# A change to a kernel

A Trainium2 kernel in raw Bass. Each change is traced through the code before it is run; then its result is given, and at the end why.

## The inputs

From the reference program:

~~~python
D_MODEL = 1024
BATCH = 1
SEQ = 256
DEPTH = 2
HEAD_DIM = 64
H_GDN = (3 * D_MODEL) // (8 * HEAD_DIM)
H_MOBA = D_MODEL // (4 * HEAD_DIM)
H_MLSTM = D_MODEL // HEAD_DIM - H_GDN - H_MOBA
W_GDN = H_GDN * HEAD_DIM
W_MOBA = H_MOBA * HEAD_DIM
W_MLSTM = H_MLSTM * HEAD_DIM
MIX_WIDTH = W_GDN + W_MOBA + W_MLSTM
CONV_WIDTH = 4
GDN_CHUNK = 64
MLSTM_CHUNK = 64
MOBA_BLOCK = 256
MOBA_TOPK = 3
MOBA_Q_BLOCK = 128
D_FF = 2816
N_SUB = 3
ALPHA = (2 * DEPTH) ** 0.25
BETA_INIT = (8 * DEPTH) ** -0.25
ADA_INIT = 0.1
LN_EPS = 1e-5
NORM_EPS = 1e-6
IN_SIZES = [3 * W_GDN, H_GDN, H_GDN, W_GDN,
            3 * W_MOBA,
            2 * W_MLSTM, W_MLSTM, H_MLSTM, H_MLSTM, W_MLSTM]
IN_SPLITS = [int(s) for s in np.cumsum(IN_SIZES)[:-1]]
D_IN = int(sum(IN_SIZES))
GRID_W = 64
CTX_LEN = 256
N_MIXERS = 4
Q_BLOCK = 128
ROPE_BASE = 10000.0
EPS = 1e-6
F32 = jnp.float32
MLA_HEADS = 16
MLA_Q_RANK = 384
MLA_KV_RANK = 256
MLA_NOPE = 64
MLA_ROPE = 32
MLA_V = 64
GLA_HEADS = 4
def setup_inputs(seed=0):
    out = dict(first_inputs(seed))
    for name, value in second_inputs(seed + 1).items():
        if name != "x":
            out[name + "_2"] = value
    return out
def setup_inputs(seed=0):
    import zlib
    import numpy as np
    out = dict(_drawn_inputs(seed))
    spreads = {}
    factors = {'ada_b': 3.015,
     'gdn_norm': 8.0,
     'mlstm_i_bias': 8.0,
     'mlstm_norm': 7.971,
     'ada_b_2': 2.808,
     'norm_g_2': 2.798,
     'mla_q_norm_2': 8.0,
     'mla_w_uq_2': 3.043,
     'mla_kv_norm_2': 8.0,
     'gla_b_gf_2': 7.374,
     'gla_b_gb_2': 8.0,
     'gla_o_norm_2': 5.885}
    for name, (base, spread) in spreads.items():
        noise = np.random.default_rng([zlib.crc32(name.encode()), seed]).standard_normal(out[name].shape)
        drawn = base * np.exp(spread * noise) if base else spread * noise
        out[name] = __import__('jax').numpy.asarray(drawn.astype(out[name].dtype))
    for name, factor in factors.items():
        out[name] = (out[name] * factor).astype(out[name].dtype)
    return out
~~~

## The kernel

This version passes the check below. Parts that the changes do not touch are left out, as marked.

~~~python
from contextlib import ExitStack
import numpy as np
import concourse.bass as bass
from concourse import mybir
ALU = mybir.AluOpType
ACT = mybir.ActivationFunctionType
AX = mybir.AxisListType
F32 = mybir.dt.float32
F32R = mybir.dt.float32r
P = 128
T = 256
D = 1024
# ... lines 13 to 45 left out
for _name, _n in [("c", 8), ("c2", 16), ("ada_b", 144), ("ada_b2", 48), ("ln_g", 48), ("ln_b", 48),
# ... lines 47 to 64 left out
        self.semaphore, self.found, self.count = semaphore, found, 0
# ... lines 66 to 70 left out
def build(nc, stream, cols_in, tab_in, wg_in, xt_in, ct_in, out, marks):
    found, order = {}, []
    with ExitStack() as ctx:
# ... lines 74 to 92 left out
        mod = sb("mod", [P, 2, 48])
# ... lines 94 to 104 left out
        PS = ctx.enter_context(nc.psum_tensor("ps", [P, 8, 512], F32))
        tensor_done, scalar_done = sem("tensor_done"), sem("scalar_done")
        vector_done, gpsimd_done = sem("vector_done"), sem("gpsimd_done")
# ... lines 108 to 113 left out
        def step(*key):
            return marks[key][1] if marks else 1
# ... lines 116 to 121 left out
        def bank(b, lo=0, hi=512):
            return PS[:, b, lo:hi]
# ... lines 124 to 127 left out
        def table(name, lo=0, n=None):
            a, m = TAB[name]
            return tab[:, a + lo:a + lo + (m - lo if n is None else n)]
        def col(name, i=0, n=1):
            a, _ = COLS[name]
            return cols[:, a + i:a + i + n]
        def tiles(ap, n):
            return ap.rearrange("p (t n) -> p t n", n=n)
        def over(ap, k):
            return ap.unsqueeze(1).to_broadcast([ap.shape[0], k, ap.shape[1]])
        def each(ap, n):
            return ap.unsqueeze(2).to_broadcast([ap.shape[0], ap.shape[1], n])
# ... lines 140 to 203 left out
        a_b = [[tiles(W(9216 + 1024 * (2 * d + s), 1024), 256) for s in range(2)] for d in range(2)]
        a_u, a_ab = [W(13312, 2048), W(18944, 2048)], [W(15360, 2048), W(20992, 2048)]
        a_r = W(17408, 512)
        a_c, a_cm = W(17408, 512), W(23040, 512)
        a_at = tiles(W(17920, 1024), 128)
        a_ato = [W(512 * d, 512) for d in range(2)]
        a_st = tiles(W(5120, 2048), 256)
        a_qd = [a_b[d][0] for d in range(2)]
        a_kq = W(1024, 2048)
        a_e = [W(13312 + 2048 * i, 2048) for i in range(2)]
        a_kd, a_kdt = [W(18944 + 1024 * d, 1024) for d in range(2)], [W(20992 + 1024 * d, 1024) for d in range(2)]
        a_o, a_sq = W(13312, 2048), W(15360, 2048)
        a_y = tiles(W(7168, 2048), 256)
        a_rs = tab[:, TAB["neg_t"][0]:TAB["neg_t"][0] + 1024]
        a_end, a_tot = small[:, 40:44], small[:, 44:48]
        def tree_bank(li):
# ... lines 220 to 225 stand in the diff
            return GATE + p // 2 if m in SPLIT_MODS and p % 2 and p < 8 else None
        def is_late(m, ch):
            return m in SPLIT_MODS and ch >= GATE
        def by_rows(m, ch):
            return m == 0 and ch < GATE
# ... lines 231 to 237 stand in the diff
            if is_late(m, ch):
                return tiles(W(7168, 512), 256)
# ... lines 240 to 248 stand in the diff
            if in_slot(m, ch):
                return ring[:, found["chunk_no", "ada", m, ch][1] % RING, 0:256]
            return mod_acc(m, ch)[:, 2 * i]
        def mod_prod(m, ch):
            return ring[:, found["chunk_no", "ada", m, ch][1] % RING, :]
        block = ctx.enter_context(nc.Block())
        @block.tensor
        def _(eng):
            done = Steps(tensor_done, found)
            last = [None]
            held = [None]
            def mm(o, l, r, start, stop, free=False):
                last[0] = nc.tensor.matmul(o, l, r, start=start, stop=stop, skip_group_check=free)
            def turn(o, i, k=128):
                last[0] = nc.tensor.transpose(o, i, ident[0:k, 0:k])
# ... lines 264 to 285 left out
            def leave(*tag):
                found[("chunk_no",) + tag] = ("", len(order))
                order.append(tag)
            def mod_cols(m, ch):
                eng.wait_ge(*step_of("modsum", m, ch))
                n = 1 if m < 6 else 2
                if ch == 0 and m:
                    eng.wait_ge(vector_done, step("mod", m - 1))
                late = 32 if is_late(m, ch) else 0
                for t in range(2):
                    for i in range(n):
                        c = (2 * ch + t) * n + i + late
                        mm(bank(7, c, c + 1), mod_sum(m, ch, i)[:, P * t:P * t + P], ones[:, 0:1], True, True)
                last[0].then_inc(tensor_done, 1)
                done.named("modcol", m, ch)
                if in_slot(m, ch):
                    found["chunk", found["chunk_no", "ada", m, ch][1]] = found["modcol", m, ch]
                if ch == 11:
                    found["modps", m] = found["modcol", m, ch]
            def ffn(l, f):
# ... lines 306 to 312 left out
                for p in range(12):
                    if p < FT // 2:
                        for j in (2 * p, 2 * p + 1):
# ... lines 316 to 341 left out
                            if j % 2 == 0 and late_ada(m, p):
                                leave("ada", m, late_ada(m, p))
                    if p >= 1:
# ... lines 345 to 352 left out
                        if p < FT // 2:
                            for i in range(2):
                                eng.wait_ge(vector_done, step("h", m, 2 * p - 2 + i))
                                for t in range(KT):
                                    down(i, t)
                        else:
                            for t in range(KT):
                                for i in range(2):
                                    if t == 0:
                                        eng.wait_ge(vector_done, step("h", m, 2 * p - 2 + i))
                                    down(i, t)
                                if t % 2 and t < KT - 1:
                                    last[0].then_inc(tensor_done, 1)
                                    done.named("accb", m, t // 2)
                        j = 2 * p - 1
# ... lines 368 to 378 stand in the diff
                    eng.wait_ge(scalar_done, step("sqc"))
                    for t in range(KT):
                        mm(bank(6, 0, 256), ones, sq_c[:, t], t == 0, t == KT - 1)
                    last[0].then_inc(tensor_done, 1)
                    done.named("ms2c")
                for t in range(KT):
                    eng.wait_ge(vector_done, step("res", m, t))
# ... lines 386 to 392 stand in the diff
                    mm(bank(5, 0, 256), ones, tiles(ff_sq, 256)[:, t], t == 0, t == KT - 1)
                last[0].then_inc(tensor_done, 1)
                done.named("var", m)
            def mixer(l):
                m = 3 * l + 1
                at = {"n": 0, "slot": 0}
                def head(ap, h, c=None):
                    a = ap[64 * (h % 2):64 * (h % 2) + 64, h // 2, :]
                    return a if c is None else a[:, P * c:P * c + P]
                def half(o, h):
                    return o[64 * (h % 2):64 * (h % 2) + 64, :]
                def project(o, w, ch, t, first=False):
                    for k in range(KT):
                        if first:
                            eng.wait_ge(*step_of("xmt", m, k))
# ... lines 408 to 411 left out
                def weights(i, ch):
                    w = tiles(take("win", l, ch), 256)
                    if i in MIXER_ADA:
                        leave("ada", m + 1, MIXER_ADA[i])
                    return w
                held_w = [None, None]
                def part(name):
# ... lines 419 to 423 left out
                    if s in MOD_AT:
                        mod_cols(m + 1, MOD_AT[s])
                    elif s - 2 in MOD_AT and MOD_AT[s - 2] == GATE - 1:
                        eng.wait_ge(vector_done, step("mod", m + 1))
                    if kind == "p":
                        ch, t = [int(x) for x in what.split(".")]
                        if t == 0:
                            held_w[:] = [weights(6 + WIN_LATER.index(ch), ch), held[0]]
# ... lines 432 to 437 left out
                    elif kind == "q":
                        ch, o = int(what), beside(s, 256)
                        w = weights(6 + WIN_LATER.index(ch), ch)
# ... lines 441 to 464 left out
                    elif kind == "lm":
                        p = int(what)
                        for h in (2 * p, 2 * p + 1):
                            mm(half(beside(s, 256), h), each(ident[:, ROW_I + h:ROW_I + h + 1], 64)[:, 0, :], r_nm, True, True, free=True)
                    elif kind == "lb":
                        h = int(what)
                        mm(beside(s, 256), each(ident[:, ROW_I + h:ROW_I + h + 1], 128)[:, 0, :], r_max, True, True)
# ... lines 472 to 498 left out
                for i, ch in enumerate(WIN_FIRST):
# ... lines 500 to 504 left out
                    if i == 2:
                        mod_cols(m + 1, 0)
                    if i == 4:
# ... lines 508 to 514 left out
                        mod_cols(m + 1, 1)
# ... lines 516 to 533 left out
                for h in range(6):
                    mm(banks(1, 1536)[:, 256 * h:256 * h + 256], each(ident[0:32, h:h + 1], 128)[:, 0, :], r_cs[0:32, :], True, True)
# ... lines 536 to 617 left out
                def tt(h, c):
                    return g_tt[:, P * (2 * h + c):P * (2 * h + c) + P]
# ... lines 620 to 700 left out
            def mla():
                m = 6
                state = {}
                def unit(n, w, cs, first=True, named=True):
                    for k in range(KT):
                        if n == 0 and cs == CS:
                            eng.wait_ge(scalar_done, step("xc6", k))
                        if n == 0 and cs == XS:
                            eng.wait_ge(scalar_done, step("xx6", k))
                        o = bank(n % 6) if cs == slice(0, 512) else bank(n % 6, cs.start, cs.stop)
                        mm(o, w[:, k, P * (n % 2):P * (n % 2) + P], xa[:, k, cs], k == 0, k == KT - 1)
                def ended(n):
                    if n % 2:
                        release()
                        found["in2", m, n] = found["chunk", held[0]]
                    else:
                        last[0].then_inc(tensor_done, 1)
# ... lines 718 to 724 stand in the diff
                        for k in range(2):
                            at = 256 * (g % 2) + P * i
                            mm(b, w[:, k, at:at + P], cq[:, 3 + k, :], k == 0, k == 1)
                    else:
                        for t in range(2):
                            for k in range(2):
                                at = P * (2 * i - 4 + t)
                                mm(b[:, 256 * t:256 * t + 256], cq[:, 3 + k, at:at + P], w[:, k, 512 + 256 * (g % 2):768 + 256 * (g % 2)], k == 0, k == 1)
                    if g % 2 and i == 3:
                        held[0] = state["ukv_no"]
                        release()
                        found["kv", g, i] = found["chunk", held[0]]
                    else:
                        last[0].then_inc(tensor_done, 1)
                        done.named("kv", g, i)
                def next_keys(j):
# ... lines 741 to 812 left out
                for i in range(2):
                    w = tiles(take("mla_in", i), 256)
                    early.append((w, held[0]))
                    ada(i)
                    for n in (2 * i, 2 * i + 1):
                        unit(n, w, CS)
                    if i == 0:
                        for t in range(KT):
                            eng.wait_ge(*step_of("sqx", t // 4))
                            mm(bank(6, 256, 512), ones, sq_x[:, t], t == 0, t == KT - 1)
                        last[0].then_inc(tensor_done, 1)
                        done.named("ms2", m)
                for i in range(2):
                    w, held[0] = early[i]
                    for n in (2 * i, 2 * i + 1):
# ... lines 828 to 834 stand in the diff
                    if i < 6:
                        ada(i)
                    if i == 5:
                        next_keys(0)
                    for n in (2 * i, 2 * i + 1):
                        if n >= 6:
                            eng.wait_ge(*step_of("in2_read", m, n - 6))
                        unit(n, w, slice(0, 512))
                        held[0] = mine
                        ended(n)
                        if n == 5:
                            for t in range(3):
                                eng.wait_ge(scalar_done, step("cqsq", t))
                                mm(bank(6), ones, tiles(cq_sq, 512)[:, t], t == 0, t == 2)
                            last[0].then_inc(tensor_done, 1)
                            done.named("cqsum", 0)
                        if n == 6:
                            eng.wait_ge(vector_done, step("cqe", 0))
                            for t in range(3, 5):
                                eng.wait_ge(scalar_done, step("cqsq", t))
                                mm(bank(6), ones, tiles(cq_sq, 512)[:, t], t == 3, t == 4)
                            last[0].then_inc(tensor_done, 1)
                            done.named("cqsum", 1)
                        if n >= 10:
                            if n == 10:
                                eng.wait_ge(vector_done, step("cqe", 1))
                                eng.wait_ge(vector_done, step("cqn", m))
                            else:
# ... lines 863 to 869 stand in the diff
                for n in range(8, 14):
                    eng.wait_ge(*step_of("in2_read", m, n))
                eng.wait_ge(vector_done, step("mod", 7))
                eng.wait_ge(scalar_done, step("k_rope"))
                for h in range(MLA_H + 1):
                    if h < MLA_H:
                        scores(h)
                    if h:
                        turned(h - 1)
                    if h + 2 < MLA_H:
                        queries(h + 2)
                    if h and h % 2 == 0:
                        weighted(h // 2 - 1)
                    if h < 12:
                        if h == 4:
# ... lines 885 to 895 left out
                for ch in range(4):
                    no = take_both("wout2", 0, ch)
                    hi, lo = tiles(low[:, (no + 1) % RING, :], 256), tiles(low[:, no % RING, :], 256)
                    eng.wait_ge(vector_done, step("olow", ch))
                    for t in range(2):
                        n = 2 * ch + t
                        b = 2 + n % 4
                        if n >= 4:
                            eng.wait_ge(vector_done, step("res2", m, n - 4))
                        at = slice(P * t, P * t + P)
                        for k in range(KT):
                            if n == 0:
                                eng.wait_ge(vector_done, step("ol", k))
                            mm(bank(b), hi[:, k, at], heads_hi(k), k == 0, False, free=True)
                            mm(bank(b), lo[:, k, at], heads_hi(k), False, False, free=True)
                            mm(bank(b), hi[:, k, at], whi_xa[:, k, :], False, k == KT - 1, free=True)
                        if t == 0:
                            last[0].then_inc(tensor_done, 1)
# ... lines 914 to 921 stand in the diff
            def gla():
                m = 7
                at = {"u": 0}
                def where(u):
                    if u < 10:
                        return u % 6
                    if u < 18:
                        return (u - 10) % 4
                    return {18: 4, 19: 5, 20: 6, 21: 7, 22: 6, 23: 7, 24: 6}[u]
                def freed(u):
                    before = {18: 16, 19: 17, 20: 18, 21: 19, 22: 20, 23: 21, 24: 22}
                    return before.get(u, u - 6 if u < 10 else u - 4)
                def unit(cols_of, both, second):
                    u = at["u"]
                    b = where(u)
# ... lines 937 to 1096 left out
            for ch in range(GATE):
                w = tiles(take("ada", 0, ch), 256)
# ... lines 1099 to 1105 left out
                if ch:
                    mod_cols(0, ch - 1)
            mod_cols(0, GATE - 1)
# ... lines 1109 to 1118 left out
        def _(eng):
# ... lines 1120 to 1124 left out
            for n, tag in enumerate(order):
# ... lines 1126 to 1131 left out
                if n == GATE - 2:
                    eng.dma_start(res[:, :, XS], xt_in.rearrange("(k p) t -> p k t", p=P)).then_inc(tokens_in, 16)
                if n == GATE + 5:
# ... lines 1135 to 1147 left out
        def _(eng):
# ... lines 1149 to 1176 left out
            def modulate():
# ... lines 1178 to 1180 left out
                highs(m, res[:, :, XS], x[:, 0:8], mod[:, 0, 0:8], range(KT))
# ... lines 1182 to 1184 left out
            def context(half):
                x = tiles(aux[:, 0, 0:32], 2)
                md = tiles(mod[:, 0, :], 2)
# ... lines 1188 to 1241 left out
            def mixer(l):
# ... lines 1243 to 1312 left out
                act(rcoef[:, 0:1], col("row_log", l), ACT.Exp, "rco", m).then_inc(scalar_done, 1)
# ... lines 1314 to 1368 left out
            def mla():
# ... lines 1370 to 1376 left out
                md = tiles(mod[:, 0, :], 2)
# ... lines 1378 to 1448 left out
            def gla():
# ... lines 1450 to 1456 left out
                md = tiles(mod[:, 1, :], 2)
# ... lines 1458 to 1461 left out
                def biased(d):
                    eng.wait_ge(tensor_done, step("ga", d))
                    for t in range(4):
                        act(a_u[d][:, 512 * t:512 * t + 512], bank(4 + t), ACT.Identity, *(("gu", d) if t == 3 else ()),
                            bias=col("b_g", 4 * d + t)).then_inc(scalar_done, 1)
# ... lines 1467 to 1565 left out
            act(c_cols[:, :, 0], col("c", 0, 8), ACT.Silu).then_inc(scalar_done, 1)
            act(sc[:, 0:8], col("c", 0, 8), ACT.Silu).then_inc(scalar_done, 1)
            eng.wait_ge(scalar_done, done.count)
            act(sc[:, 8:24], col("c2", 0, 16), ACT.Silu, "sc").then_inc(scalar_done, 1)
# ... lines 1570 to 1577 left out
        def _(eng):
# ... lines 1579 to 1583 left out
            def tt(o, a, b, op, *key):
                return do(v.tensor_tensor(o, a, b, op), *key)
            def ts(o, a, s1, op0, s2=None, op1=None, *key):
                return do(v.tensor_scalar(o, a, s1, None, op0) if op1 is None else v.tensor_scalar(o, a, s1, s2, op0, op1), *key)
            def stt(o, a, s, b, op0, op1, *key):
                return do(v.scalar_tensor_tensor(out=o, in0=a, scalar=s, in1=b, op0=op0, op1=op1), *key)
            def copy(o, a, *key):
                return do(v.tensor_copy(o, a), *key)
            MUL, ADD, SUB = ALU.mult, ALU.add, ALU.subtract
            def mod_part(m, ch):
                vecs = [i for i in range(1 if m < 6 else 2) if i not in by_gpsimd(m, ch)]
                if not vecs:
                    return
                n = found["chunk_no", "ada", m, ch][1]
                w = tiles(ring[:, n % RING, :], 256)
                acc = mod_acc(m, ch)
# ... lines 1600 to 1606 stand in the diff
                        c = sc[:, k:k + 1] if m < 6 else sc[:, 8 + 2 * k + i:9 + 2 * k + i]
                        a = acc[:, 2 * i + k % 2, :]
                        if k < 2:
                            ts(a, w[:, k, :], c, MUL).then_inc(vector_done, 1)
                        else:
                            eng.wait_ge(vector_done, done.count + 1 - 2 * len(vecs))
                            stt(a, w[:, k, :], c, a, MUL, ADD, *(("modacc", m, ch) if k == KT - 1 and i == vecs[-1] else ())).then_inc(vector_done, 1)
                found["chunk", n] = found["modacc", m, ch]
                pair = acc.rearrange("p (v e) n -> p v e n", e=2)
                eng.wait_ge(vector_done, done.count)
# ... lines 1617 to 1629 stand in the diff
                if m >= 2:
                    eng.wait_ge(scalar_done, step("xm_a", m - 2))
                o = mod[:, m % 2, :]
                x = aux[:, m % 2, :]
                if m in SPLIT_MODS:
                    eng.wait_ge(vector_done, done.count)
                    tt(o[:, 0:16], bank(7, 0, 16), col("ada_b", 24 * m, 16), ADD, "mod", m).then_inc(vector_done, 1)
                    eng.wait_ge(vector_done, done.count)
                    ts(x[:, 0:8], o[:, 8:16], 1.0, ADD, None, None, "aux", m).then_inc(vector_done, 1)
                elif m < 6:
                    eng.wait_ge(vector_done, done.count)
                    tt(o[:, 0:24], bank(7, 0, 24), col("ada_b", 24 * m, 24), ADD, "mod", m).then_inc(vector_done, 1)
                    eng.wait_ge(vector_done, done.count)
                    ts(x[:, 0:8], o[:, 8:16], 1.0, ADD).then_inc(vector_done, 1)
                    if m % 3 == 1:
                        eng.wait_ge(vector_done, done.count)
                        ts(x[:, 8:16], o[:, 16:24], 1.0, ADD, None, None, "aux", m).then_inc(vector_done, 1)
                    else:
                        eng.wait_ge(vector_done, done.count)
# ... lines 1649 to 1655 stand in the diff
                    tt(tiles(x[:, 0:16], 2), tiles(x[:, 0:16], 2), each(col("norm_g", 8 * (m - 6), 8), 2), MUL, "aux", m).then_inc(vector_done, 1)
            def affine(o, i, scale, bias, kts, *key):
                eng.wait_ge(vector_done, done.count)
                for t in kts:
                    ts(o[:, t], i[:, t], scale[:, t:t + 1], MUL, bias[:, t:t + 1], ADD, *(key if t == kts[-1] else ())).then_inc(vector_done, 1)
                    if key:
                        found["xmt", key[1], t] = (vector_done.name, done.count)
            def lows(m, c):
                n = of_ffn(m // 3, (m % 3) // 2, c)
                eng.wait_ge(scalar_done, step("whole", m, c))
                tt(tiles(low[:, n % RING, :], 256), tiles(ring[:, n % RING, :], 256), whi(c).bitcast(F32), SUB, "low", m, c).then_inc(vector_done, 1)
            def low_tokens(m):
                for t in range(KT):
                    eng.wait_ge(scalar_done, step("xh", m, t))
                    if t == 0:
                        eng.wait_ge(vector_done, done.count)
                    tt(xlo[:, t, :], xa[:, t, XS], xhi[:, t, :].bitcast(F32), SUB, "xl", m, t).then_inc(vector_done, 1)
            def modulate():
                m, x = 0, aux[:, 0, :]
                affine(xa[:, :, XS], res[:, :, XS], x[:, 0:8], mod[:, 0, 0:8], range(KT), "xm_d", m)
# ... lines 1676 to 1682 left out
            def norm(m):
                g = aux[:, m % 2, 8:16]
                eng.wait_ge(tensor_done, step("accb", m, 0))
                if m in SPLIT_MODS:
                    gate(m)
# ... lines 1688 to 1706 left out
                if m < 5:
                    co = aux[:, (m + 1) % 2, :]
                    eng.wait_ge(vector_done, done.count)
                    tt(co[:, 16:24], col("ln_g", 8 * m, 8), co[:, 0:8], MUL).then_inc(vector_done, 1)
                    tt(co[:, 24:32], col("ln_b", 8 * m, 8), co[:, 0:8], MUL).then_inc(vector_done, 1)
                    eng.wait_ge(vector_done, done.count)
                    tt(co[:, 24:32], co[:, 24:32], mod[:, (m + 1) % 2, 0:8], ADD).then_inc(vector_done, 1)
# ... lines 1714 to 1732 left out
                else:
                    affine(res[:, :, XS], cen, col("ln_g", 40, 8), col("ln_b", 40, 8), range(4, 8))
                    eng.wait_ge(vector_done, done.count)
                    tt(sq_x[:, 4:8], res[:, 4:8, XS], res[:, 4:8, XS], MUL, "sqx", 1).then_inc(vector_done, 1)
                eng.wait_ge(scalar_done, step("normed", m))
            def ffn(l, f):
                m = 3 * l + 2 * f
                if m == 0:
                    modulate()
                for c, (kind, j) in enumerate(FFN_ORDER):
                    if kind == "w13":
                        eng.wait_ge(scalar_done, step("sil", m, j))
                        eng.wait_ge(vector_done, done.count)
                        tt(ff_h, ff_sil[j % 2], bank(4 + j % 3, 256, 512), MUL, "hf", m, j).then_inc(vector_done, 1)
                        if j >= 4:
                            eng.wait_ge(tensor_done, step("down", m, j - 4))
                        eng.wait_ge(vector_done, done.count)
                        copy(hhi[:, j % 4, :], ff_h).then_inc(vector_done, 1)
                        eng.wait_ge(vector_done, done.count)
                        tt(hlo[:, j % 4, :], ff_h, hhi[:, j % 4, :].bitcast(F32), SUB, "h", m, j).then_inc(vector_done, 1)
# ... lines 1753 to 1762 stand in the diff
                at = {"n": 0}
                def conv(t, src, *key):
                    y = qkv[:, t if t < 9 else t - 7]
                    def cw(tap):
                        return col("gconv", 36 * l + 9 * tap + t) if t < 9 else col("mconv", 24 * l + 6 * tap + t - 16)
                    eng.wait_ge(vector_done, done.count)
                    ts(y, src, cw(3), MUL).then_inc(vector_done, 1)
                    for back in (1, 2):
                        eng.wait_ge(vector_done, done.count)
                        stt(y[:, back:], src[:, :T - back], cw(3 - back), y[:, back:], MUL, ADD).then_inc(vector_done, 1)
                    eng.wait_ge(vector_done, done.count)
                    stt(y[:, 3:], src[:, :T - 3], cw(0), y[:, 3:], MUL, ADD, "conv", m, t).then_inc(vector_done, 1)
                    if key:
                        found[key] = found["conv", m, t]
                def normalise(h):
                    eng.wait_ge(scalar_done, step("mexp", m, h))
# ... lines 1779 to 1827 left out
                def fill(n):
                    for s in range(at["n"], at["n"] + n):
# ... lines 1830 to 1832 left out
                        if s - 1 in MOD_AT and MOD_AT[s - 1] == GATE - 1:
# ... lines 1834 to 1836 left out
                def rows():
# ... lines 1838 to 1847 left out
                    ts(rkeep, r_cs[:, P - 1:P], col("row_keep"), MUL).then_inc(vector_done, 1)
# ... lines 1849 to 1868 left out
                for i, ch in enumerate(WIN_FIRST):
# ... lines 1870 to 1872 left out
                    if ch == 12:
                        ts(r_u, bank(1, 256, 512), col("row_bias", l), ADD, col("row_sign"), MUL, "proj_read", m, i).then_inc(vector_done, 1)
# ... lines 1875 to 1963 left out
                stt(xa[:, 0:3, CS], tiles(o_rstd, 256), col("gdn_norm", l), zg, MUL, MUL, "oa_done", m).then_inc(vector_done, 1)
                fill(len(BESIDE) - at["n"])
                eng.wait_ge(tensor_done, step("lmu", m))
                eng.wait_ge(vector_done, done.count)
                stt(l_h, banks(6, 768), -1.0 / HD, l_h, MUL, ADD, "lcen", m).then_inc(vector_done, 1)
                eng.wait_ge(tensor_done, step("lvar", m))
                ts(l_rstd, banks(4, 768), 1.0 / HD, MUL, EPS, ADD, "lve", m).then_inc(vector_done, 1)
                eng.wait_ge(scalar_done, step("mixed_a", m))
                for t in range(3):
                    stt(xa[:, 5 + t, CS], tiles(l_h, 256)[:, t], col("ml_norm", 3 * l + t), tiles(l_rstd, 256)[:, t], MUL, MUL,
                        *(("mixed", m) if t == 2 else ())).then_inc(vector_done, 1)
                norm(m)
            def mla():
                m = 6
                rope = table("rope")
                x3 = tiles(xn2, 512)
                eng.wait_ge(tensor_done, step("ms2", m))
                ts(rs2[:, 256:512], bank(6, 256, 512), 1.0 / D, MUL, EPS, ADD, "ms2e", m).then_inc(vector_done, 1)
# ... lines 1982 to 2007 stand in the diff
                    if h > 1:
                        eng.wait_ge(tensor_done, step("s2", h - 2))
                    q = q_h[h % 2]
                    eng.wait_ge(vector_done, done.count)
                    tt(q[0:96, :], PS[0:96, 0, :], rope[0:96, :], MUL).then_inc(vector_done, 1)
                    tt(q_rot[64:96, :], PS[96:128, 0, :], rope[96:128, :], MUL).then_inc(vector_done, 1)
                    eng.wait_ge(vector_done, done.count)
                    tt(q[64:96, :], q[64:96, :], q_rot[64:96, :], ADD, "q_read", h).then_inc(vector_done, 1)
                def maxima(h):
                    eng.wait_ge(tensor_done, step("s2", h))
                    if h > 1:
                        eng.wait_ge(scalar_done, step("exp2", h - 2))
                    nm = nmx[:, 4 * (h % 2):4 * (h % 2) + 4]
                    do(v.tensor_reduce(nm[:, 0:2], tiles(bank(2), 256), AX.X, ALU.max, negate=True)).then_inc(vector_done, 1)
                    do(v.tensor_reduce(nm[:, 2:4], tiles(banks(3, 1024), 512), AX.X, ALU.max, negate=True)).then_inc(vector_done, 1)
# ... lines 2023 to 2044 left out
                def out_low(ch):
                    n = found["chunk_no", "wout2", 0, ch][1]
                    eng.wait_ge(scalar_done, step("oround", ch))
                    tt(low[:, n % RING, :], ring[:, n % RING, :], low[:, (n + 1) % RING, :].bitcast(F32), SUB, "olow", ch).then_inc(vector_done, 1)
                q_part(0)
                q_part(1)
                for h in range(MLA_H + 1):
                    if h < MLA_H:
                        maxima(h)
                    if h:
                        pt_copy(h - 1)
                    if h < MLA_H:
                        normalise(h)
                    if h + 2 < MLA_H:
                        q_part(h + 2)
                    if h < 12:
                        kv_copy(h // 4 + 1, h % 4)
                    if h and h % 2 == 0:
                        out_part(h // 2 - 1)
                    if h > 2 and h % 2:
                        heads_low((h - 3) // 2)
# ... lines 2066 to 2073 stand in the diff
                            stt(res[:, t, cs], PS[:, 2 + t % 4, cs], mod[:, 0, 32 + 2 * t + s:33 + 2 * t + s], res[:, t, cs], MUL, ADD,
                                *(("res2", m, t) if s == 0 else ())).then_inc(vector_done, 1)
            def gla():
                m = 7
                eng.wait_ge(tensor_done, step("ms2", m))
                eng.wait_ge(vector_done, done.count)
                ts(rs2[:, 0:512], bank(6), 1.0 / D, MUL, EPS, ADD, "ms2e", m).then_inc(vector_done, 1)
                eng.wait_ge(scalar_done, step("rs2", m))
                eng.wait_ge(tensor_done, step("y2", 6, 7))
                eng.wait_ge(vector_done, done.count)
                x3 = tiles(xn2, 512)
                x = tiles(aux[:, 1, 0:32], 2)
                md = tiles(mod[:, 1, :], 2)
                for t in range(KT + 1):
                    if t < KT:
                        tt(x3[:, t], res[:, t, :], rs2[:, 0:512], MUL, "xn7", t).then_inc(vector_done, 1)
                    if t:
                        eng.wait_ge(vector_done, step("xn7", t - 1))
# ... lines 2092 to 2097 stand in the diff
                ones1 = table("ones")
                def sums(d, s):
                    for h in range(4):
                        do(v.tensor_tensor_scan(a_b[d][s][:, h], ones1, a_u[d][:, 512 * h + 256 * s:512 * h + 256 * s + 256], 0.0, MUL, ADD)).then_inc(vector_done, 1)
                def backward(s):
                    eng.wait_ge(vector_done, done.count)
                    tt(a_b[1][s], a_b[1][s], tiles(a_u[1], 512)[:, :, 256 * s:256 * s + 256], SUB, *(() if s else ("cum",))).then_inc(vector_done, 1)
                for d in range(2):
                    eng.wait_ge(scalar_done, step("gln", d))
                    stt(a_u[d], a_u[d], 0.0, a_ab[d], ALU.min, SUB).then_inc(vector_done, 1)
                    eng.wait_ge(vector_done, done.count)
                    sums(d, 1)
                    sums(d, 0)
                eng.wait_ge(vector_done, done.count)
                ts(a_tot, a_b[1][1][:, :, T - 1], GATE_SCALE, MUL, None, None).then_inc(vector_done, 1)
                ts(a_end, a_b[0][0][:, :, T - 1], GATE_SCALE, MUL, None, None).then_inc(vector_done, 1)
# ... lines 2114 to 2171 left out
                for h in range(5):
                    if h < 4:
                        tt(o4[:, h], tiles(banks(0, 2048)[:, 512 * h:512 * h + 512], 256), over(tiles(a_rs, 256)[:, h], 2), MUL, "aon", h).then_inc(vector_done, 1)
                    if h:
                        eng.wait_ge(vector_done, step("aon", h - 1))
                        for dvh in range(2):
                            k = 2 * h - 2 + dvh
                            eng.wait_ge(*(step_of("in2_read", m, 17 + k) if k else step_of("gate0")))
                            stt(a_y[:, k, :], o4[:, h - 1, dvh], col("o_norm", dvh), a_gate[:, k], MUL, MUL, "aod", k).then_inc(vector_done, 1)
                for ch in range(4):
                    eng.wait_ge(tensor_done, step("y2", m, ch))
                    for t in (2 * ch, 2 * ch + 1):
                        stt(tiles(ff_res, 256)[:, t], bank(4 + ch, 256 * (t % 2), 256 * (t % 2) + 256), mod[:, 1, 32 + 2 * t:33 + 2 * t],
# ... lines 2185 to 2190 left out
                for t in range(KT):
                    stt(tiles(ff_cen, 256)[:, t], tiles(ff_res, 256)[:, t], col("final_g", t), ff_rstd, MUL, MUL,
# ... lines 2193 to 2195 left out
            for ch in range(GATE):
                eng.wait_ge(tensor_done, step("modrow", 0, ch))
                if ch >= 2:
                    eng.wait_ge(tensor_done, step("modcol", 0, ch - 2))
# ... lines 2200 to 2210 left out
        def _(eng):
            done = Steps(gpsimd_done, found)
            def mod_chunk(m, ch):
                n = found["chunk_no", "ada", m, ch][1]
# ... lines 2215 to 2220 left out
                nc.gpsimd.tensor_tensor(tiles(prod, 256), tiles(prod, 256), each(sc[:, 0:8], 256), ALU.mult).then_inc(gpsimd_done, 1)
# ... lines 2222 to 2226 left out
            for m in (2, 5):
                for ch in range(GATE):
# ... lines 2229 to 2241 left out
    both = [first[:, li] + first[:, li].T for li in range(6)]
# ... lines 2243 to 2261 left out
def parameter_columns(a):
# ... lines 2263 to 2272 left out
    put("ada_b2", by_tile(a["ada_b_2"]))
# ... lines 2274 to 2298 left out
def chunk_of(tag, a):
    kind = tag[0]
    if kind == "ada":
        m, ch = tag[1:]
# ... lines 2303 to 2311 left out
        l, ch = tag[1:]
# ... lines 2313 to 2374 left out
~~~

## The check

Each version is built for the chip and then run in the instruction-level simulator with its race detector on. The run must end, and the outputs must be finite and agree with the reference within bounds. A version can fail by a data race, a semaphore race, a deadlock, NaN or inf, wrong values, a read of memory that it has not written, or a refusal by the build. The simulator fills memory that was never written with NaN and refuses most reads of bytes that still belong to an earlier tile.

## Change 1, to the kernel above

~~~diff
--- before.py
+++ after.py
@@ -220,6 +220,11 @@
             return 7 if li % 2 == 0 else 6
         GATE, SPLIT_MODS = 8, (0, 2, 5)
         MIXER_ADA = {0: 0, 1: 1, 3: 2, 4: 3, 6: 4, 8: 5, 10: 6, 11: 7}
+        LATE_MODS = [(6, ch) for ch in range(GATE, 12)] + [(7, ch) for ch in range(GATE)]
+        def ada_of(m, p):
+            if m != 5:
+                return p
+            return p - 2 if 2 <= p < GATE + 2 else None
         def beside(s, n=384):
             return bank(0, 0, n) if s % 2 == 0 else bank(7, 128, 128 + n)
         def late_ada(m, p):
@@ -231,7 +236,7 @@
         def by_gpsimd(m, ch):
             return [0] if m in (2, 5) and ch < GATE else []
         def mod_acc(m, ch):
-            if m == 7:
+            if m == 7 or m == 6 and ch >= GATE:
                 return tiles(W(12800 + 1024 * (ch % 4), 1024), 256)
             if m == 6:
                 return tiles(W(6144, 1024), 256)
@@ -240,9 +245,14 @@
             return tiles(W(6144 + 512 * (ch % 2), 512), 256)
         def mod_before(m, ch):
             if is_late(m, ch):
-                return ch - 1 if ch > GATE else None
-            back = {6: 1, 7: 4}.get(m, 2)
-            return ch - back if ch >= back else None
+                return (m, ch - 1) if ch > GATE else None
+            if (m, ch) in LATE_MODS:
+                i = LATE_MODS.index((m, ch))
+                return LATE_MODS[i - 4] if i >= 4 else None
+            if m == 7:
+                return None
+            back = {6: 1}.get(m, 2)
+            return (m, ch - back) if ch >= back else None
         def in_slot(m, ch):
             return m in (2, 5) and ch < GATE
         def mod_sum(m, ch, i):
@@ -368,11 +378,12 @@
                         release()
                         c += 1
                         found["down", m, j] = found["down", m, j - 1] = found["chunk", held[0]]
-                    leave("ada", m + 1, p)
+                    if ada_of(m, p) is not None:
+                        leave("ada", m + 1, ada_of(m, p))
                     if p and late_ada(m, p - 1):
                         mod_cols(m, late_ada(m, p - 1))
-                    if p:
-                        mod_cols(m + 1, p - 1)
+                    if p and ada_of(m, p - 1) is not None:
+                        mod_cols(m + 1, ada_of(m, p - 1))
                 found["acc", m] = found["accb", m, 3] = found["down", m, FT - 1]
             def norm_sums(m):
                 if m == 5:
@@ -386,7 +397,7 @@
                     mm(bank(4, 0, 256), ones, tiles(ff_res, 256)[:, t], t == 0, t == KT - 1)
                 last[0].then_inc(tensor_done, 1)
                 done.named("mu", m)
-                if m % 3 != 1:
+                if m % 3 != 1 and m != 5:
                     mod_cols(m + 1, 11)
                 for t in range(KT):
                     eng.wait_ge(scalar_done, step("sq", m, t // 2))
@@ -718,7 +729,7 @@
                         done.named("in2", m, n)
                 def ada(i):
                     for c in (2 * i, 2 * i + 1):
-                        leave("ada", 7, c)
+                        leave("ada", *LATE_MODS[c])
                 def keys_values(g, i):
                     w, b = state["ukv"], bank(6)
                     if i < 2:
@@ -828,7 +839,7 @@
                         unit(n, w, XS)
                         ended(n)
                 for c in (0, 1):
-                    mod_cols(7, c)
+                    mod_cols(*LATE_MODS[c])
                 for i in range(2, 7):
                     w = tiles(take("mla_in", i), 256)
                     mine = held[0]
@@ -863,7 +874,7 @@
                                 kv_read(0, n - 11)
                             keys_values(0, n - 10)
                     for c in (2 * i - 2, 2 * i - 1):
-                        mod_cols(7, c)
+                        mod_cols(*LATE_MODS[c])
                 eng.wait_ge(*step_of("in2_read", m, 12))
                 queries(0)
                 queries(1)
@@ -914,8 +925,11 @@
                             done.named("y2", m, n)
                     release()
                     found["y2", m, 2 * ch + 1] = found["chunk", held[0]]
+                    leave("ada", 7, GATE + ch)
                     if ch:
                         next_sums(2 * ch - 2)
+                        mod_cols(7, GATE + ch - 1)
+                mod_cols(7, 11)
                 next_sums(6)
                 last[0].then_inc(tensor_done, 1)
                 done.named("ms2", 7)
@@ -1600,7 +1614,7 @@
                 if m == 0 and ch == 0:
                     eng.wait_ge(scalar_done, step("sc"))
                 if mod_before(m, ch) is not None:
-                    eng.wait_ge(tensor_done, step("modcol", m, mod_before(m, ch)))
+                    eng.wait_ge(tensor_done, step("modcol", *mod_before(m, ch)))
                 eng.wait_ge(landed[n % RING], loads(n))
                 for k in range(KT):
                     for i in vecs:
@@ -1617,13 +1631,17 @@
                 tt(pair[:, :, 0, :], pair[:, :, 0, :], pair[:, :, 1, :], ADD, "modsum", m, ch).then_inc(vector_done, 1)
             def gate(m):
                 eng.wait_ge(tensor_done, step("modps", m))
-                eng.wait_ge(tensor_done, step("modcol", m + 1, 10))
+                eng.wait_ge(tensor_done, step("modcol", m + 1, 10 if m < 5 else GATE - 1))
                 eng.wait_ge(vector_done, done.count)
                 tt(mod[:, m % 2, 16:24], bank(7, 48, 56), col("ada_b", 24 * m + 16, 8), ADD, "gate", m).then_inc(vector_done, 1)
                 eng.wait_ge(vector_done, done.count)
                 ts(aux[:, m % 2, 8:16], mod[:, m % 2, 16:24], 1.0, ADD, 0.5, MUL).then_inc(vector_done, 1)
+            def late_gate(m):
+                eng.wait_ge(tensor_done, step("modcol", 7, GATE - 1 if m == 6 else 11))
+                eng.wait_ge(vector_done, done.count)
+                tt(tiles(mod[:, m % 2, 32:48], 2), tiles(bank(7, 32, 48), 2), each(col("ada_b2", 24 * (m - 6) + 16, 8), 2), ADD, "gate", m).then_inc(vector_done, 1)
             def modulation(m):
-                if m in SPLIT_MODS:
+                if m in SPLIT_MODS or m >= 6:
                     eng.wait_ge(tensor_done, step("modcol", m, GATE - 1))
                 else:
                     eng.wait_ge(tensor_done, step("modps", m))
@@ -1649,7 +1667,7 @@
                         ts(x[:, 8:16], o[:, 16:24], 1.0, ADD, 0.5, MUL, "aux", m).then_inc(vector_done, 1)
                 else:
                     eng.wait_ge(vector_done, done.count)
-                    tt(tiles(o, 2), tiles(bank(7, 0, 48), 2), each(col("ada_b2", 24 * (m - 6), 24), 2), ADD, "mod", m).then_inc(vector_done, 1)
+                    tt(tiles(o[:, 0:32], 2), tiles(bank(7, 0, 32), 2), each(col("ada_b2", 24 * (m - 6), 16), 2), ADD, "mod", m).then_inc(vector_done, 1)
                     eng.wait_ge(vector_done, done.count)
                     ts(x[:, 0:16], o[:, 16:32], 1.0, ADD).then_inc(vector_done, 1)
                     eng.wait_ge(vector_done, done.count)
@@ -1753,10 +1771,12 @@
                     if c + 3 < len(FFN_ORDER):
                         lows(m, c + 3)
                     if kind == "w13" and j % 2:
-                        mod_part(m + 1, j // 2)
+                        if ada_of(m, j // 2) is not None:
+                            mod_part(m + 1, ada_of(m, j // 2))
                     elif kind == "w13" and late_ada(m, j // 2):
                         mod_part(m, late_ada(m, j // 2))
-                mod_part(m + 1, 11)
+                if ada_of(m, 11) is not None:
+                    mod_part(m + 1, 11)
                 norm(m)
             def mixer(l):
                 m = 3 * l + 1
@@ -1982,26 +2002,27 @@
                 eng.wait_ge(scalar_done, step("rs2", m))
                 for t in range(KT):
                     tt(x3[:, t, XS], res[:, t, XS], rs2[:, 256:512], MUL, "xn6", t).then_inc(vector_done, 1)
-                for ch in range(5):
-                    mod_part(7, ch)
+                for c in range(5):
+                    mod_part(*LATE_MODS[c])
                 eng.wait_ge(tensor_done, step("in2", m, 5))
                 eng.wait_ge(vector_done, done.count)
                 tt(k_rot[64:96, :], PS[64:96, 5, :], rope[64:96, :], MUL).then_inc(vector_done, 1)
                 tt(q_rot[64:96, :], PS[96:128, 5, :], rope[96:128, :], MUL, "in2_read", m, 5).then_inc(vector_done, 1)
                 eng.wait_ge(vector_done, done.count)
                 tt(k_rot[64:96, :], k_rot[64:96, :], q_rot[64:96, :], ADD, "kr").then_inc(vector_done, 1)
-                mod_part(7, 5)
-                for i, ch in ((0, 6), (1, 7)):
+                mod_part(*LATE_MODS[5])
+                for i, c in ((0, 6), (1, 7)):
                     eng.wait_ge(tensor_done, step("cqsum", i))
                     eng.wait_ge(scalar_done, step("xx6", 7))
                     ts(rs2[:, 512 * i:512 * i + 512], bank(6), 1.0 / (384, 256)[i], MUL, EPS, ADD, "cqe", i).then_inc(vector_done, 1)
-                    mod_part(7, ch)
+                    mod_part(*LATE_MODS[c])
                 eng.wait_ge(scalar_done, step("cqr", m))
                 for t in range(5):
                     g = col("q_norm", t) if t < 3 else col("kv_norm", t - 3)
                     stt(cq[:, t], cq[:, t], g, rs2[:, 0:512] if t < 3 else rs2[:, 512:1024], MUL, MUL, *(("cqn", m) if t == 4 else ())).then_inc(vector_done, 1)
-                for ch in range(8, 12):
-                    mod_part(7, ch)
+                for c in range(8, 12):
+                    mod_part(*LATE_MODS[c])
+                late_gate(6)
                 modulation(7)
                 def q_part(h):
                     eng.wait_ge(tensor_done, step("q2", h))
@@ -2066,8 +2087,10 @@
                     if 13 <= h < 16:
                         out_low(h - 13)
                 heads_low(7)
-                out_low(3)
                 for ch in range(4):
+                    mod_part(7, GATE + ch)
+                    if ch == 1:
+                        out_low(3)
                     for t in (2 * ch, 2 * ch + 1):
                         eng.wait_ge(tensor_done, step("y2", m, t))
                         for s, cs in ((1, CS), (0, XS)):
@@ -2092,6 +2115,7 @@
                         ts(xa[:, t - 1, XS], x3[:, t - 1, XS], x[:, t - 1, 0:1], MUL, md[:, t - 1, 0:1], ADD, "xd", t - 1).then_inc(vector_done, 1)
                 eng.wait_ge(tensor_done, step("in2", m, 0))
                 copy(a_r, bank(0), "in2_read", m, 0).then_inc(vector_done, 1)
+                late_gate(7)
                 for d in range(2):
                     eng.wait_ge(scalar_done, step("gu", d))
                     stt(a_ab[d], a_u[d], -1.0, a_u[d], MUL, ALU.max, "gab", d).then_inc(vector_done, 1)
~~~

### Trace

1. The diff, in order.
- `LATE_MODS` lists (6,8..11) then (7,0..7). `ada_of` shifts module 6's chunks 0..7 to p = 2..9 of the m = 5 feed-forward.
- `mod_acc`: (6, ch>=8) moves to `W(12800 + 1024*(ch%4))`. `mod_before` now returns (m, ch) pairs.
- `ffn` on the tensor queue: `leave` and `mod_cols` go through `ada_of`. `norm_sums` drops `mod_cols(6, 11)`.
- `mla` on the tensor queue: the 12 early chunks come from `LATE_MODS`. The `wout2` loop gains (7,8..11), which write bank 7 columns 32..47.
- Vector: changed waits in `mod_part`, `gate` and `modulation`; new `late_gate`; `modulation` for m>=6 covers 32 columns only.
- Vector `mla`: `late_gate(6)` before `modulation(7)`, `mod_part(7, GATE + ch)` in the output loop, `out_low(3)` moved. Vector `gla`: `late_gate(7)` after the copy of bank 0.

2. Chunk coverage in m = 5. `ada_of(5, p)` gives None at p = 0, 1; 0 at p = 2; 3 at p = 5; 7 at p = 9; None at 10, 11. The tensor queue calls `mod_cols(6, ada_of(5, p-1))` at p = 3..10, so chunks 0..7 are summed. The vector queue uses the same function at `j // 2`, and its final `mod_part(m + 1, 11)` is skipped for m = 5. Both sides match. `gate(5)` waits on ("modcol", 6, 7), which exists. `mod_cols(6, 11)` left `norm_sums`, and chunk 11 is now made by `LATE_MODS[3]`.

3. Columns. For m>=6, `c = (2 * ch + t) * n + i` with n = 2: chunk 0 gives 0..3, chunk 7 gives 28..31, chunk 8 gives 32..35, chunk 11 gives 44..47. `modulation` reads 0:32 with 16 bias values; `late_gate` reads 32:48 with 8 biases at 24*(m-6)+16. Shapes are [P,8,2] on all three operands. Each instruction has one PSUM tensor input, so the operands are legal for the Vector engine.

4. Accumulators. LATE index 4 is (7,0), slot 0, and waits for modcol of index 0, (6,8), also slot 0. Index 11 is (7,7), slot 3, and waits for (7,3). Chunks (7,8..11) get None from `mod_before`; is their reuse of slots 0..3 ordered? `late_gate(6)` sits earlier on the vector queue and waits for ("modcol", 7, 7), the last tensor increment of (7,4..7). That wait covers it. Whether attention data lives in W 12800..16895 during the output loop lies in left-out lines.

5. Is the module-6 gate lost before it is read? (7,0..7) write columns 0..31 of bank 7, apart from 32..47. `late_gate(6)` waits for (7,7), after which the tensor engine meets `wait_ge(vector_done, step("mod", 7))` before the score loop. `modulation(7)` follows `late_gate(6)`, so the read has completed. `mod_cols(7, 0)` waits for mod 6, which protects columns 0..31. The gate for the `stt` into `res` comes from `mod[:, 0, 32 + ...]`, written by `late_gate(6)` long before. This closes.

6. The output loop. `leave("ada", 7, 8 + ch)` follows each `release()`. For ch = 1, 2, 3 `mod_cols(7, 8..10)` runs, then `mod_cols(7, 11)`. Vector runs `mod_part(7, 8)`, evacuates tiles 0 and 1, then `mod_part(7, 9)`, `out_low(3)`, and so on. The tensor side's direct waits on the vector queue name olow 3 only at ch = 3, and before ch 2 ends they name modsum (7,9) at most. Nothing printed forms a cycle; `RING` and `take_both` are left out. These matmuls use bank 7, while the output tiles use banks 2..5.

7. `late_gate(7)`. Vector `gla` does `copy(a_r, bank(0), "in2_read", m, 0)`, then `late_gate(7)`: a wait for ("modcol", 7, 11), a wait for its own earlier work, and `tt(... tiles(bank(7, 32, 48), 2) ...)`. The producer is ordered. Who overwrites bank 7 next?

8. The scalar function `biased(d)` waits for ("ga", d) and reads `bank(4 + t)` for t = 0..3, so ga 0 fills banks 4, 5, 6 and 7, each 512 wide. Bank 7 columns 32..47 are inside the last one. The ga matmuls are in left-out tensor lines; can they be holding for `late_gate(7)`? Its key is ("gate", 7), new in this diff, and no hunk adds a tensor wait for it. Could a later vector step stand in? The next vector statement after `late_gate(7)` is `eng.wait_ge(scalar_done, step("gu", 0))`. gu 0 is the increment of `biased(0)` at t = 3, which itself waits for ga 0. A tensor wait on any vector step beyond that point would make ga 0 wait on itself, a cycle that the passing version cannot contain. Thus ga 0 can wait at most for `in2_read` 7,0, the increment just before `late_gate(7)`.

9. Could the tensor engine write bank 7 for ga 0 before the vector read? After in2_read 7,0 is signalled, the vector engine still has the wait and the `tt`, while the tensor engine is free to go on. Its own queue order puts modcol (7,11) before ga, but nothing holds ga behind the vector read. So the read of bank 7 32:48 and the ga write of the same bytes are unordered. The Trainium skill's PSUM page says a TensorE write and a VectorE read in one bank and quadrant at once raise a collision, and the hardware neither arbitrates nor stalls. A late read would also return gate pre-activations in place of the modulation.

10. Neighbours. In the older order `modulation(7)` read all 48 columns during `mla`, before `wait_ge(vector_done, step("mod", 7))`, so bank 7 carried nothing into `gla`. The change leaves 16 live columns there, without a reader's signal that the tensor queue observes. The final use of `mod[:, 1, 32 + ...]` on the vector queue is after its write, with waits on `vector_done` that cover the write in between, so that side is sound.

11. Weighing. Arithmetic, columns, accumulator reuse and the module-6 gate come out right. The fault that stands is the unordered pair on bank 7 in `gla`: the `late_gate(7)` read against the ga 0 matmuls. It holds whatever the left-out tensor lines contain, short of a cycle in the old code. Wrong values are the consequence, but the race detector should speak first. The forecast is a data race.

Verdict before the run: it fails with a data race (chance of passing: 14 in 100).

### Result

The version failed with a data race.

~~~text
PsumBankConflict: PSUM bank conflict (core 0): PE WRITE(ps) and the earlier DVE READ(ps) both use PSUM bank 7, partitions 0-31, and nothing orders them: the earlier instruction is DVE instruction #2134 and engine PE is only synchronized with DVE instructions through #2133.
Prior Instruction I-18030 : DVE TensorTensor wait:S[vector_done]>=2133 out=[dt.float32@mod_set+80:[[96, 128], [1, 16]]] in=[dt.float32@ps_set+3616:[[4096, 128], [1, 16]], dt.float32@cols_set+208:[[485, 128], [1, 8], [0, 2]]] op=AluOpType.add  update:S[vector_done]++1
Current Instruction I-10797 :  PE Matmult out=[dt.float32@ps_set+3584:[[4096, 128], [1, 512]]] in=[dt.float32@wk_set+17408:[[23552, 16], [1, 512]], dt.float32@tab_set+2752:[[3264, 16], [1, 128]]] start_tensor_calc=True stop_tensor_calc=True tile_size=(32, 128) tile_position=(0, 0)  update:S[tensor_done]++1
~~~

## Trying a fix

Step 9 found it: DVE #2134 is the `late_gate(7)` add on bank 7, waiting for 2133, the `in2_read` 7,0 copy. PE is synchronized only through 2133 when its `Matmult` writes the bank. Moving the call before that copy puts the read under the existing synchronization.

~~~diff
--- before.py
+++ after.py
@@ -2114,7 +2114,7 @@
                         eng.wait_ge(vector_done, step("xn7", t - 1))
                         ts(xa[:, t - 1, XS], x3[:, t - 1, XS], x[:, t - 1, 0:1], MUL, md[:, t - 1, 0:1], ADD, "xd", t - 1).then_inc(vector_done, 1)
+                late_gate(7)
                 eng.wait_ge(tensor_done, step("in2", m, 0))
                 copy(a_r, bank(0), "in2_read", m, 0).then_inc(vector_done, 1)
-                late_gate(7)
                 for d in range(2):
                     eng.wait_ge(scalar_done, step("gu", d))
~~~

With the swap the gate read takes count 2133 and `in2_read` 7,0 becomes 2134, so the synchronization that PE already has through the named copy should cover both. The new earlier wait is for modcol (7,11), which the tensor queue issues in `mla`, so no cycle is apparent. No count or space changes. The remaining risk is a fault hidden later in `gla`, or synchronization reaching PE by a left-out path. Chance of passing: 88 in 100.

The patched version passed the check.

The patched version passed, which bears out the cause, though it was not run on a chip. The move cures the fault and takes back no part of the change. It gives up some freedom of order: the `bank(0)` copy now stands behind the gate read and its wait for modcol (7,11). The forecast's "No count or space changes" holds only for totals, since the forecast itself moves `in2_read` to 2134. That PE waits on the named copy rests on left-out lines. `late_gate(6)` needs no such move, as `modulation(7)` follows it.

## Why change 1 failed

The rule that decides: a wait on a count that another queue's compute instructions raise covers that queue's compute instructions up to that count and, by itself, none after it. The message applies it here, and the Trainium skill's PSUM page adds that the bank and quadrant are what must be guarded. Before the change, the tensor wait for `step("mod", 7)` in `mla` covered the read of all 48 columns.

On a chip the old order is a real hazard (not run). The page says a TensorE write and a VectorE read of one bank and quadrant collide without arbitration, and a late read would take other values into the final gate.

The trace in hindsight. The forecast of a data race was right, and steps 8 and 9 decided it. Step 8 bounded the wait of ga 0 from printed lines although the ga matmuls stood in left-out ones, and the message agrees with that bound. Step 4 left the contents of W 12800..16895 open, and step 6 left `RING` and `take_both` open. The patched version keeps those lines and passed, which settles them for the simulator only. No second fault showed.

To carry over. When part of a PSUM bank is read later than before, find the next writer of the same bank and quadrant and the highest count of the reader's queue that its waits cover, directly or through a third queue. A read placed just after that count is unprotected, even when an increment one place earlier is waited for.
